# A change to a kernel

A Trainium2 kernel in raw Bass. Each change is traced through the code before it is run; then its result is given, and at the end why.

## The inputs

From the reference program:

~~~python
D_MODEL = 1024
BATCH = 1
SEQ = 256
DEPTH = 2
CHUNK = 64
N_A = DEPTH // 2
N_B = DEPTH - N_A
N_DENSE = (DEPTH + 1) // 2
N_MOE = DEPTH // 2
GMLP_CHUNK = 128
A_FFN = 6 * D_MODEL
A_HALF = A_FFN // 2
A_GROUPS = 8
A_GROUP_DIM = A_HALF // A_GROUPS
B_HEAD_DIM = 64
B_HEADS = D_MODEL // B_HEAD_DIM
Q_BLOCK = 128
D_FF = ((8 * D_MODEL // 3 + 255) // 256) * 256
N_EXPERTS = 8
TOP_K = 2
D_EXPERT = 7 * D_MODEL // 2
RMS_EPS = 1e-6
NEG_INF = -1e30
DEPTH_2 = 1
MIX_WIDTH = D_MODEL
ATT_HEADS = 8
ATT_HEAD_DIM = 64
ATT_W = ATT_HEADS * ATT_HEAD_DIM
ROPE_DIM = ATT_HEAD_DIM // 4
ROPE_THETA = 500000.0
MOBA_BLOCK = 256
MOBA_TOPK = 3
Q_BLOCK_2 = 64
MLSTM_HEADS = 4
MLSTM_QK_DIM = 64
MLSTM_V_DIM = 128
ML_QK_W = MLSTM_HEADS * MLSTM_QK_DIM
ML_V_W = MLSTM_HEADS * MLSTM_V_DIM
MLSTM_CHUNK = 64
D_FF_2 = 4 * D_MODEL
EPS = 1e-6
IN_SPLITS = (ATT_W, ATT_W, ATT_W, ML_QK_W, ML_QK_W, ML_V_W, ML_V_W, MLSTM_HEADS, MLSTM_HEADS)
_drawn_inputs = setup_inputs
def setup_inputs(seed=0):
    out = dict(first_inputs(seed))
    for name, value in second_inputs(seed + 1).items():
        if name != "x":
            out[name + "_2"] = value
    return out
def setup_inputs(seed=0):
    import zlib
    import numpy as np
    out = dict(_drawn_inputs(seed))
    spreads = {}
    factors = {'kv_norm_g': 8.0,
     'kv_b_f': 2.775,
     'k_norm_g': 2.831,
     'b_norm_g': 3.402,
     'q_norm_g': 8.0,
     'b_igate_2': 64.0,
     'g_mlstm_out_2': 66.917,
     'g_mix_post_2': 54.525,
     'g_mlp_pre_2': 55.826,
     'g_mlp_post_2': 84.64,
     'm_norm_g': 4.067}
    for name, (base, spread) in spreads.items():
        noise = np.random.default_rng([zlib.crc32(name.encode()), seed]).standard_normal(out[name].shape)
        drawn = base * np.exp(spread * noise) if base else spread * noise
        out[name] = __import__('jax').numpy.asarray(drawn.astype(out[name].dtype))
    for name, factor in factors.items():
        out[name] = (out[name] * factor).astype(out[name].dtype)
    return out
~~~

## The kernel

This version passes the check below. Parts that the changes do not touch are left out, as marked.

~~~python
from contextlib import ExitStack
import math
import numpy as np
import concourse.bass as bass
from concourse import mybir
ALU = mybir.AluOpType
ACT = mybir.ActivationFunctionType
F32 = mybir.dt.float32
I32 = mybir.dt.int32
U32 = mybir.dt.uint32
F32R = mybir.dt.float32r
AX_X = mybir.AxisListType.X
P = 128
S = 256
NT = S // P
D = 1024
KD = D // P
BANK = 512
SLAB = KD * BANK
SLOTS = 7
# ... lines 21 to 32 left out
HD = 64
AUG = HD + 2
KA, QA = 0, HEADS * AUG
VA, GA = 2 * HEADS * AUG, 2 * HEADS * AUG + D
ROW = GA + D
E = 8
D_EXP = 3584
UPS = D_EXP // BANK
DOWNS = D_EXP // (4 * P)
# ... lines 42 to 56 left out
UNITS_OF = [(kind, s, part) for kind, s in ORDER for part in range(UP_PARTS if kind == "up" else DOWN_PARTS)]
# ... lines 58 to 68 left out
QKVG = ("K", "Q", "V", "K", "Q", "V", "G", "G")
# ... lines 70 to 76 left out
    at = 16 * s + 4 * q + kk
# ... lines 78 to 132 left out
        self.eng, self.sem, self.n, self.offset = eng, sem, 0, 0
    def then(self, ins):
        ins.then_inc(self.sem, 1)
        self.n += 1
        self.eng.wait_ge(self.sem, self.offset + self.n)
def build(nc, t, out):
    with ExitStack() as ctx:
        def sb(name, shape, dt=F32):
            return ctx.enter_context(nc.sbuf_tensor(name, shape, dt))
        def sem(name):
            return ctx.enter_context(nc.semaphore(name))
        arena_at = -(-nc.sbuf_base // 32) * 32
        ctx.enter_context(nc.sbuf_tensor("arena", [P, SLOTS * SLAB + NT * ROW + 32 * S + KD * S + 8], F32))
# ... lines 146 to 157 left out
        work_all = place(NT * ROW, SLOTS * SLAB, "work_all", F32)
        work_r = place(NT * ROW, SLOTS * SLAB, "work_r", F32R)
        hT_at = SLOTS * SLAB + NT * ROW
        hT_all = place(32 * S, hT_at, "hT_all", F32)
        hT_hi_all = place(32 * S, hT_at, "hT_hi_all", F32R)
        xT_all = place(KD * S, hT_at + 32 * S, "xT_all", F32)
        xT_hi_all = place(KD * S, hT_at + 32 * S, "xT_hi_all", F32R)
        e_high = place(5 * UNIT, hT_at, "e_high", F32R)
        assert 5 * UNIT == 32 * S + KD * S
        h_all = sb("h_all", [P, NT * D])
        xn_all = sb("xn_all", [P, NT * D])
        ident = sb("ident", [P, P])
        causal = sb("causal", [P, S])
        upto = sb("upto", [P, P])
        ones = sb("ones", [P, P])
        iota = sb("iota", [P, P])
        gains = sb("gains", [P, 74])
        w_forget = sb("w_forget", [P, KD, HEADS])
        w_router = sb("w_router", [P, KD, E])
        w_if = sb("w_if", [P, KD, 2 * ML_H])
        b_forget = sb("b_forget", [P, HEADS])
        b_if = sb("b_if", [P, 2 * ML_H])
        stats = sb("stats", [P, 368])
        routing = sb("routing", [P, 160])
        cum = routing[:, 0:2 * HEADS]
# ... lines 183 to 190 stand in the diff
        G = [ctx.enter_context(nc.psum_tensor(f"G{i}", [P, BANK], F32)) for i in range(4)]
        SM = [ctx.enter_context(nc.psum_tensor(f"SM{i}", [P, BANK], F32)) for i in range(2)]
        T = [ctx.enter_context(nc.psum_tensor(f"T{i}", [P, BANK], F32)) for i in range(2)]
        hT = hT_all[:, :].rearrange("p (k s) -> p k s", s=S)
        work = work_all[:, :].rearrange("p (c n) -> p c n", c=NT)
        h = h_all[:, :].rearrange("p (c n) -> p c n", c=NT)
        xn = xn_all[:, :].rearrange("p (c n) -> p c n", c=NT)
        xT = xT_all[:, :].rearrange("p (k s) -> p k s", s=S)
        xT_hi = xT_hi_all[:, :].rearrange("p (k s) -> p k s", s=S)
        xT_lo = xT_lo_all[:, :].rearrange("p (k s) -> p k s", s=S)
        hT_hi = hT_hi_all[:, :].rearrange("p (k s) -> p k s", s=S)
        hT_lo = work_r[:, 0:32 * S].rearrange("p (k s) -> p k s", s=S)
        xT_sum = xT_sum_all[:, :].rearrange("p (k s) -> p k s", s=S)
        turned_p = xT_sum_all[:, 0:4 * S].rearrange("p (b s) -> p b s", b=4)
        aT_lo = work_r[:, :].rearrange("p (c n) -> p c n", c=NT)
        mixed_lo = hT_hi[:, KD:2 * KD, :]
        def p_of(u, nk):
            return xn_all[:, D + (u % 4) * S:D + (u % 4) * S + nk]
        ws_raw = hT_all[:, 24 * S:24 * S + GROUPS * P].rearrange("p (g j) -> p g j", g=GROUPS)
        x_scaled = hT_all[:, 0:KD * S].rearrange("p (k s) -> p k s", s=S)
        gain_rows = hT_all[0:74, 23 * S:23 * S + P]
        wsT = hT_all[:, 28 * S:28 * S + GROUPS * P]
        post_gain1 = work[:, 0, PROJ:PROJ + D]
        post_gain2 = ring[:, 6 * SLAB + KD * S:6 * SLAB + KD * S + D]
# ... lines 215 to 420 left out
        y_hi_ready = sem("y_hi_ready")
        y_lo_ready = sem("y_lo_ready")
        gather_full = sem("gather_full")
        gathered = [sem("gathered_s"), sem("gathered_v")]
        scatter_full = sem("scatter_full")
# ... lines 426 to 431 stand in the diff
        index_full = sem("index_full")
        index_ready = sem("index_ready")
        e_turned = sem("e_turned")
# ... lines 435 to 440 stand in the diff
        e_silu = work_all[:, 2560:3072]
        e_hid = work_all[:, 3072:4096].rearrange("p (b n) -> p b n", b=2)
        e_hT_hi = work_r[:, 4096:5120].rearrange("p (b n) -> p b n", b=2)
# ... lines 444 to 446 left out
        COLS = 2 * E + 1
        best = routing[:, 0:16].rearrange("p (c e) -> p c e", c=NT)
        row_gains = xn[:, 1, :]
        unused = work_all[:, 6144:6144 + D]
        top8 = routing[:, 16:32].rearrange("p (c e) -> p c e", c=NT)
        topi = routing[:, 32:48].rearrange("p (c e) -> p c e", c=NT)
        sel = routing[:, 48:64].rearrange("p (c e) -> p c e", c=NT)
        rank = routing[:, 64:64 + NT * COLS].rearrange("p (c e) -> p c e", c=NT)
        gate = routing[:, 100:100 + NT * COLS].rearrange("p (c e) -> p c e", c=NT)
        tmp8 = routing[:, 136:144]
        gap = routing[:, 144:146]
        g1 = routing[:, 146:148]
        g2 = routing[:, 148:150]
        total = routing[:, 150:151]
        roundsf = routing[:, 151:152]
# ... lines 462 to 481 left out
        def log_sigmoid(dve, V, steps, z, w, dst, ez_ready, ez1_ready, ln_ready, logf_ready, n, z_ready):
# ... lines 483 to 486 left out
            V.scalar_tensor_tensor(out=dst, in0=z, scalar=0.0, in1=w, op0=ALU.min, op1=ALU.subtract).then_inc(logf_ready, 1)
# ... lines 488 to 493 left out
        def e_consumed(eng, it, n):
            kind, s, part = UNITS_OF[n]
# ... lines 496 to 499 left out
            elif n < UNITS - 1:
                eng.wait_ge(down_used, it * (2 * DOWNS - 1) + (2 * s + part + 1))
# ... lines 502 to 509 left out
        def e_make_hi(act, it, n):
# ... lines 511 to 513 left out
            elif n >= LEAD:
                act.wait_ge(down_used, it * (2 * DOWNS - 1))
                act.wait_ge(y_full, it * 2)
            nc.scalar.copy(e_hi_unit(n), e_raw(n, e_arrived)).then_inc(e_hi, 1)
# ... lines 518 to 521 left out
        def expert_hidden_free(eng, it, p):
            if p >= 2:
                eng.wait_ge(down_used, it * (2 * DOWNS - 1) + 2 * (p - 1))
            elif p == 0:
                eng.wait_ge(y_full, it * 2)
            else:
                eng.wait_ge(down_used, it * (2 * DOWNS - 1))
        def second_head_copy(copy, mul, g, bank):
            if g < 12:
                dst = hT[0:HD, 2 * g:2 * g + 2, :]
# ... lines 532 to 538 left out
        def _(sp):
# ... lines 540 to 542 left out
            def qk_columns(s):
                what = QKVG[s]
# ... lines 545 to 572 left out
            def fill(e, n):
                kind, s, part = UNITS_OF[n]
# ... lines 575 to 624 left out
        def _(pool):
            steps = Steps(pool, pool_step)
            steps.then(nc.gpsimd.memset(ident[:, :], 0.0))
            nc.gpsimd.affine_select(out=ident[:, :], in_=ident[:, :], compare_op=ALU.not_equal, fill=1.0, base=0,
                                    pattern=[[-1, P]], channel_multiplier=1).then_inc(consts_ready, 1)
            steps.then(nc.gpsimd.memset(ones[:, :], 1.0))
            nc.gpsimd.affine_select(out=upto[:, :], in_=ones[:, :], compare_op=ALU.is_ge, fill=0.0, base=0,
                                    pattern=[[1, P]], channel_multiplier=-1).then_inc(consts_ready, 1)
            steps.then(nc.gpsimd.memset(causal[:, :], 0.0))
            nc.gpsimd.affine_select(out=causal[:, :], in_=causal[:, :], compare_op=ALU.is_ge, fill=MASKED, base=P,
                                    pattern=[[-1, S]], channel_multiplier=1).then_inc(consts_ready, 1)
            nc.gpsimd.iota(iota[:, :], pattern=[[1, P]], base=0, channel_multiplier=0,
                           allow_small_or_imprecise_dtypes=True).then_inc(consts_ready, 1)
# ... lines 638 to 654 left out
            pool.dma_start(w_forget[:, :, :], kv_w[:, :, 2 * D:2 * D + HEADS]).then_inc(small_landed, 16)
# ... lines 656 to 658 left out
            pool.dma_start(b_forget[:, :], t["kv_b_f"].rearrange("(a n) -> a n", a=1).to_broadcast([P, HEADS])
                          ).then_inc(small_landed, 16)
            pool.dma_start(b_if[:, 0:ML_H], t["b_igate_2"].to_broadcast([P, ML_H])).then_inc(small_landed, 16)
# ... lines 662 to 683 stand in the diff
            roots = [0]
            def take_root(w):
                roots[0] += 1
# ... lines 687 to 689 left out
            def odd_turn(tf, tc, g, copy):
                act.wait_ge(tf, g + 1)
                copy(T[1]).then_inc(tc[1], 1)
# ... lines 693 to 696 left out
            def high_turn(tf, g, c, gc):
                for j in range(2):
                    act.wait_ge(tf, g + j + 1)
                    at = slice(c * P, (c + 1) * P)
                    if gc is None:
                        ins = nc.scalar.copy(xT_hi[:, 4 * j:4 * j + 4, at], T[j][:, :].rearrange("p (k s) -> p k s", k=4))
                    else:
                        for k in range(4 * j, 4 * j + 4):
                            ins = nc.scalar.mul(xT_hi[:, k, at], T[j][:, k % 4 * P:(k % 4 + 1) * P], gains[:, gc + k:gc + k + 1])
# ... lines 706 to 713 left out
            def scaled_high(c):
                for j in range(2):
                    act.wait_ge(scaled_ready, 2 * c + j + 1)
                    at = slice(c * P, (c + 1) * P)
                    nc.scalar.copy(xT_hi[:, 4 * j:4 * j + 4, at], x_scaled[:, 4 * j:4 * j + 4, at]).then_inc(split_copied, 1)
# ... lines 719 to 730 left out
            def spatial_copies():
                act.wait_ge(turned, base + 2)
                for j in range(2):
                    nc.scalar.copy(wsT[:, j * BANK:(j + 1) * BANK], T[j][:, :]).then_inc(turned_copied[j], 1)
            def high_norm_copies(tf, base, gc):
                for j in range(4):
                    act.wait_ge(tf, base + j + 1)
                    if gc is None:
                        nc.scalar.copy(xT_hi_all[:, 2 * j * S:2 * (j + 1) * S], T[j % 2][:, :]).then_inc(split_copied, 1)
# ... lines 740 to 756 left out
            def hidden_high(tf, g, s, par, per, to=None):
                act.wait_ge(tf, g + 1)
                nc.scalar.copy((to or hT_hi)[:, s * per:(s + 1) * per, par * P:(par + 1) * P],
                               T[par][:, 0:per * P].rearrange("p (k s) -> p k s", k=per)).then_inc(split_copied, 1)
# ... lines 761 to 806 left out
            def qk_copy(s, c):
                n = 2 * s + c
                what, half = QKVG[s], QKVG[:s].count(QKVG[s])
# ... lines 810 to 812 left out
                if what in "KQ":
                    at = (KA if what == "K" else QA) + 8 * half * AUG
                    dst = work[:, c, at:at + 8 * AUG].rearrange("p (h e) -> p h e", e=AUG)[:, :, 0:HD]
# ... lines 816 to 820 left out
                elif what == "V":
                    nc.scalar.mul(work[:, c, VA + half * BANK:VA + (half + 1) * BANK], G[c][:, :], rstd[:, c:c + 1]).then_inc(qk.done, 1)
# ... lines 823 to 833 left out
            def step(u):
                w = u - 2
                if 0 <= w < 2 * HEADS:
# ... lines 837 to 841 left out
                    nc.scalar.copy(turned_p[:, w % 4, 0:nk], T[g % 2][:, 0:nk]).then_inc(turned_copied[g % 2], 1)
# ... lines 843 to 866 left out
            def gated_high(j):
                act.wait_ge(turned, base + j + 1)
                nc.scalar.copy(hT_hi[:, 2 * j:2 * j + 2, :], T[j % 2][:, :].rearrange("p (k s) -> p k s", k=2)).then_inc(split_copied, 1)
# ... lines 870 to 890 left out
            def gather_copy(it):
                for half in range(2):
                    act.wait_ge(gather_full, it * 2 + (half + 1))
                    nc.scalar.copy(xg_hi[:, half * BANK:(half + 1) * BANK], G[2 + half][:, :]).then_inc(gathered[0], 1)
            def e_turn(it, what):
                g = TURN_OF[what]
                act.wait_ge(e_turned, it * len(TURNS) + g + 1)
                if what == "route":
                    ins = nc.scalar.copy(routeT, T[1][:, 0:2 * P])
                else:
                    expert_hidden_free(act, it, what)
                    ins = nc.scalar.copy(e_hT_hi[:, what % 2, :], T[g % 2][:, :])
# ... lines 903 to 905 left out
            rounds = act.value_load(rounds_i[0:1, 0:1], min_val=1, max_val=2)
            with act.Fori(0, rounds * E) as it:
                for n in range(0, UNITS, 2):
                    kind, s, part = UNITS_OF[n]
                    for ahead in (n + LEAD, n + LEAD + 1):
                        e_make_hi(act, it, ahead)
                        if (kind, s, ahead) == ("down", DOWNS - 2, n + LEAD):
                            gather_copy(it + 1)
                            e_turn(it, DOWNS - 1)
                    if kind == "up" and part == 0 and s:
                        e_turn(it, s - 1)
                        if s == 1:
                            e_turn(it, "route")
                    if kind == "up" and part:
# ... lines 920 to 929 stand in the diff
            base += 4
            pr_base = base
            def pr_copy(s, c):
# ... lines 933 to 935 left out
                dst = work[:, c, s * BANK:(s + 1) * BANK]
                if s < pr.slabs - 1:
                    nc.scalar.mul(dst, G[c][:, :], rstd[:, c:c + 1]).then_inc(pr.done, 1)
                else:
                    act.wait_ge(half_rstd_ready, 2)
                    nc.scalar.activation(dst, G[c][:, :], ACT.Tanh, scale=half_rstd[:, c:c + 1]).then_inc(pr.done, 1)
            def turn2_copies(at):
                what = TURNS2_AT.get(at - 1, ("",))
                if what[0] == "h":
                    g = TURN2_NO["h", what[2]]
                    act.wait_ge(turned2, pr_base + g + 1)
                    second_head_copy(nc.scalar.copy, nc.scalar.mul, what[2], T[g % 2]).then_inc(turned2_copied[g % 2], 1)
                elif what[0] == "att":
                    g = TURN2_NO[what]
                    act.wait_ge(turned2, pr_base + g + 1)
                    nc.scalar.copy(hT_hi[:, 0:4, what[1] * P:(what[1] + 1) * P],
                                   T[g % 2][:, :].rearrange("p (k s) -> p k s", k=4)).then_inc(split_copied, 1)
            def step2(u):
                w = u - 2
                if 0 <= w < UNITS2:
# ... lines 956 to 959 left out
                    nc.scalar.copy(turned_p[:, w % 4, 0:nk], T[g % 2][:, 0:nk]).then_inc(turned2_copied[g % 2], 1)
# ... lines 961 to 1017 left out
            act.dma_start(post_gain2, t["g_mlp_post_2"].to_broadcast([P, D])).then_inc(post_landed[1], 16)
# ... lines 1019 to 1045 left out
        def _(pe):
# ... lines 1047 to 1081 left out
            def split_ready(n):
                if early(n):
                    pe.wait_ge(e_lo, rounds * (E * UNITS) + (n - MOE_AFTER + 1))
# ... lines 1085 to 1169 left out
            nc.tensor.transpose(SM[0][:, 0:KD], gain_rows[0:KD, :], ident[0:KD, 0:KD]).then_inc(gains_turned, 1)
# ... lines 1171 to 1207 left out
            nc.tensor.transpose(SM[0][:, 0:74], gain_rows[:, :], ident[0:74, 0:74]).then_inc(gains_turned, 1)
# ... lines 1209 to 1350 left out
            def router(c):
                for j in range(2):
                    pe.wait_ge(tc[j], base // 2 + c + 1)
                chunks(SM[c][:, 0:E], xT, c, w_router, E).then_inc(logits_full, 1)
# ... lines 1355 to 1363 left out
            nc.tensor.matmul(G[0][:, 0:E], upto[:, :], sel[:, 0, :], start=True, stop=True)
            nc.tensor.matmul(G[0][:, E:2 * E], ones[:, :], sel[:, 0, :], start=True, stop=False)
            pe.wait_ge(sel_ready, 2)
            nc.tensor.matmul(G[0][:, E:2 * E], upto[:, :], sel[:, 1, :], start=False, stop=True).then_inc(ranks_full, 1)
            nc.tensor.matmul(G[1][:, 0:E], ones[:, :], sel[:, 0, :], start=True, stop=False)
            nc.tensor.matmul(G[1][:, 0:E], ones[:, :], sel[:, 1, :], start=False, stop=True).then_inc(small_full, 1)
            def gather():
                for half in range(2):
                    for c in range(NT):
                        pe.wait_ge(xn_ready, half + 1 if c == 0 else half + 3)
                        for k in range(4 * half, 4 * half + 4):
                            ins = nc.tensor.matmul(G[2 + half][:, k % 4 * P:(k % 4 + 1) * P], xn[:, c, k * P:(k + 1) * P],
                                                   pick[:, c, :], start=(c == 0 and k % 4 == 0), stop=(c == NT - 1 and k % 4 == 3))
                    ins.then_inc(gather_full, 1)
            def next_tokens(it):
                pe.wait_ge(pick_ready, it + 2)
                pe.wait_ge(e_turned_lo, it * DOWNS + 2)
# ... lines 1381 to 1386 stand in the diff
                    ins = nc.tensor.transpose(G[2 + k // 4][:, k % 4 * P:(k % 4 + 1) * P], xn[:, 0, k * P:(k + 1) * P], ident[:, :])
                    if k % 4 == 3:
                        ins.then_inc(gather_full, 1)
            def scatter(c, full, banks):
                for b in range(2):
                    at = slice(b * BANK, (b + 1) * BANK)
                    nc.tensor.matmul(banks[b][:, :], routeT[:, c * P:(c + 1) * P], y_hi[:, at], start=True, stop=False)
                    nc.tensor.matmul(banks[b][:, :], routeT[:, c * P:(c + 1) * P], y_lo[:, at], start=False, stop=True
# ... lines 1395 to 1400 stand in the diff
                else:
                    if what == 3:
                        pe.wait_ge(index_ready, it + 1)
                    pe.wait_ge(up_read, it * UPS + what + 3)
                    blocks = [e_hid[:, what % 2, k * P:(k + 1) * P] for k in range(4)]
                if g == 3:
                    pe.wait_ge(e_turned_hi, it * len(TURNS) + 2)
                else:
                    pe.wait_ge(e_turned_lo, it * DOWNS + (0 if g < 2 else 1 if g == 2 else g - 2))
# ... lines 1410 to 1416 stand in the diff
            rounds = pe.value_load(rounds_i[0:1, 0:1], min_val=1, max_val=2)
            with pe.Fori(0, rounds * E) as it:
                for n, (kind, s, part) in enumerate(UNITS_OF):
                    w_hi, w_lo = e_hi_unit(n), e_raw(n, e_low)
                    if kind == "up":
# ... lines 1422 to 1426 left out
                        for kk in range(2):
                            k = 2 * part + kk
                            for b in range(2):
                                at = slice((2 * kk + b) * BANK, (2 * kk + b + 1) * BANK)
                                ins = three_products(G[2 * (s % 2) + b][:, :], xg_hi[:, k * P:(k + 1) * P],
# ... lines 1432 to 1442 stand in the diff
                                e_turn(it, "route")
                        if s == 3 and part == 2:
                            next_tokens(it)
                        if s == UPS - 1 and part == 3:
                            pe.wait_ge(up_read, it * UPS + (UPS - 2) + 3)
# ... lines 1448 to 1454 stand in the diff
                            pe.wait_ge(e_turned_lo, it * DOWNS + (s + 1))
                        final = s == DOWNS - 1 and part == 1
                        pe.wait_ge(e_lo, it * UNITS + (n + 1))
                        for kk in range(2):
                            k = 2 * part + kk
                            for b in range(2):
                                at = slice(kk * D + b * BANK, kk * D + (b + 1) * BANK)
                                ins = three_products(SM[b][:, :], e_hT_hi[:, s % 2, k * P:(k + 1) * P],
                                                     e_hT_lo[:, s % 2, k * P:(k + 1) * P], w_hi[:, at], w_lo[:, at],
                                                     s == 0 and k == 0, final and kk == 1)
                                if final and kk == 1:
                                    ins.then_inc(y_full, 1)
# ... lines 1467 to 1473 stand in the diff
            scatter(1, last_scatter, G[2:4])
            tf, tc = turned2, turned2_copied
            base = 0
            pe.wait_ge(e_turned_lo, rounds * (E * DOWNS))
# ... lines 1478 to 1480 left out
            def gate_logits():
                pe.wait_ge(sum_ready, 2)
                for c in range(NT):
                    ins = chunks(SM[0][:, c * 2 * ML_H:(c + 1) * 2 * ML_H], xT_sum, c, w_if, 2 * ML_H)
# ... lines 1485 to 1488 left out
            def turns2_at(at):
                what, *which = TURNS2_AT.get(at, ("",))
                for n in which:
                    if what == "att":
# ... lines 1493 to 1642 left out
        def _(dve):
# ... lines 1644 to 1647 left out
            def even_turn(tf, tc, g, copy):
                dve.wait_ge(tf, g + 1)
                copy(T[0]).then_inc(tc[0], 1)
# ... lines 1651 to 1661 left out
            def tile_rstd(c):
                var, r, near = variance[:, 0:1], rstd[:, c:c + 1], correction[:, 0:1]
                roots[0] += 1
                V.tensor_scalar(var, ss[:, c:c + 1], 1.0 / D, EPS, ALU.mult, ALU.add).then_inc(variance_ready, 1)
# ... lines 1666 to 1721 left out
            def hidden_low(tc, s, par, per, to=None):
# ... lines 1723 to 1727 left out
                dst = to if to is not None else hT_lo[:, at[0], at[1]]
                V.tensor_tensor(dst, src, high, ALU.subtract).then_inc(tc[par], 1)
# ... lines 1730 to 1732 left out
            def add_down(full, c):
                for b in (2 * c, 2 * c + 1):
                    dve.wait_ge(down_full, full + b + 1)
                    dst = h[:, c, (b % 2) * BANK:(b % 2 + 1) * BANK]
                    V.tensor_tensor(dst, dst, G[b][:, :], ALU.add).then_inc(h_ready, 1)
# ... lines 1738 to 1740 left out
            V.tensor_copy(gains[:, 0:KD], SM[0][:, 0:KD]).then_inc(gains_ready, 1)
# ... lines 1742 to 1748 left out
            def scaled_low(c):
                for j in range(2):
# ... lines 1751 to 1753 left out
                    V.tensor_tensor(xT_lo[:, 4 * j:4 * j + 4, at], x_scaled[:, 4 * j:4 * j + 4, at],
                                    xT_hi[:, 4 * j:4 * j + 4, at].bitcast(F32), ALU.subtract).then_inc(tc[j], 1)
# ... lines 1756 to 1802 left out
            for s in range(au.slabs):
# ... lines 1804 to 1808 left out
                for c in range(NT):
# ... lines 1810 to 1815 left out
                    V.tensor_tensor(mixed, SM[c][:, 0:GDIM], at, ALU.mult).then_inc(mixed_read, 1)
# ... lines 1817 to 1902 left out
            def head_norms(p):
# ... lines 1904 to 1910 left out
                if p == 0:
                    dve.wait_ge(small_full, 2)
                    V.tensor_copy(cum, SM[1][:, 0:2 * HEADS]).then_inc(sums_copied, 1)
# ... lines 1914 to 1933 left out
            def step(u):
# ... lines 1935 to 1942 left out
                if 0 <= w < 2 * HEADS:
# ... lines 1944 to 1947 left out
                    V.tensor_scalar(out_of(hd, q), SM[q][:, 0:HD], rinv[:, w:w + 1], 0.5, ALU.mult, ALU.mult).then_inc(att1.out_done, 1)
            def gate_half(half, c):
                dve.wait_ge(qk.done, 2 * (6 + half) + c + 1)
                dve.wait_ge(att1.out_done, 2 * 8 * (half + 1))
                dst = work[:, c, GA + half * BANK:GA + (half + 1) * BANK]
# ... lines 1953 to 1977 left out
            def gated_low2(j):
                high_parts[0] += 1
                dve.wait_ge(split_copied, high_parts[0])
                V.tensor_tensor(hT_hi[:, HEADS + 2 * j:HEADS + 2 * j + 2, :], T[j % 2][:, :].rearrange("p (k s) -> p k s", k=2),
                                hT_hi[:, 2 * j:2 * j + 2, :].bitcast(F32), ALU.subtract).then_inc(tc[j % 2], 1)
# ... lines 1983 to 1988 left out
            base += 4
            rest_low(bo)
# ... lines 1991 to 1999 stand in the diff
                even_turn(tf, tc, base + 2 * c, lambda bank: V.tensor_copy(
                    xT[:, 0:4, c * P:(c + 1) * P], bank[:, :].rearrange("p (k s) -> p k s", k=4)))
            def normed(c, half):
                at = slice(half * BANK, (half + 1) * BANK)
                V.scalar_tensor_tensor(out=xn[:, c, at], in0=h[:, c, at], scalar=rstd[:, c:c + 1], in1=row_gains[:, at],
                                       op0=ALU.mult, op1=ALU.mult).then_inc(xn_ready, 1)
            def choose(c):
                dve.wait_ge(logits_full, c + 1)
                logit = SM[c][:, 0:E]
# ... lines 2009 to 2011 left out
                steps.then(V.tensor_scalar(best[:, c, :], iota[:, 0:E], topi[:, c, 0:1], None, ALU.is_equal))
                V.scalar_tensor_tensor(out=sel[:, c, :], in0=iota[:, 0:E], scalar=topi[:, c, 1:2], in1=best[:, c, :],
# ... lines 2014 to 2026 left out
            V.tensor_tensor(gap, top8[:, :, 1], top8[:, :, 0], ALU.subtract).then_inc(gap_diff, 1)
# ... lines 2028 to 2030 left out
            def make_pick(it):
                for c in range(NT):
                    ins = V.tensor_scalar(pick[:, c, :], iota[:, :], 1.0, rank[:, c, bass.ds(it, 1)], ALU.add, ALU.is_equal)
                ins.then_inc(pick_ready, 1)
            def gather_copy(it):
                for half in range(2):
                    dve.wait_ge(gathered[0], it * 2 + (half + 1))
                    at = slice(half * BANK, (half + 1) * BANK)
                    V.tensor_tensor(xg_lo[:, at], G[2 + half][:, :], xg_hi[:, at].bitcast(F32), ALU.subtract
                                    ).then_inc(gathered[1], 1)
            def e_turn(it, p):
# ... lines 2042 to 2044 left out
                V.tensor_tensor(e_hT_lo[:, p % 2, :], T[g % 2][:, :], e_hT_hi[:, p % 2, :].bitcast(F32), ALU.subtract
                                ).then_inc(e_turned_lo, 1)
# ... lines 2047 to 2050 left out
            steps.then(V.tensor_reduce(total, G[1][:, 0:E], AX_X, ALU.max))
            steps.then(V.tensor_scalar(roundsf, total, float(P), 1.0, ALU.is_gt, ALU.add))
            steps.then(V.tensor_copy(rounds_i[:, 0:1], roundsf))
            steps.then(V.tensor_scalar(roundsf, roundsf, float(E), -1.0, ALU.mult, ALU.add))
            V.tensor_copy(rounds_i[:, 1:2], roundsf).then_inc(rounds_ready, 1)
            gather_copy(0)
            steps.then(V.tensor_scalar(rank[:, :, E:2 * E], rank[:, :, 0:E], float(-P), None, ALU.add))
# ... lines 2058 to 2060 left out
            steps.then(V.tensor_tensor(g2, gap, g1, ALU.mult))
            steps.then(V.tensor_tensor(g1, g1, g2, ALU.subtract))
            for c in range(NT):
# ... lines 2064 to 2073 stand in the diff
                    if (kind, s, part) == ("up", 4, 0):
                        dve.wait_ge(index_full, it + 1)
                        V.tensor_copy(token_of[:, :], T[0][:, 0:1]).then_inc(index_ready, 1)
                    for ahead in (n + LEAD, n + LEAD + 1):
                        e_make_lo(dve, it, ahead)
# ... lines 2079 to 2091 stand in the diff
                        dve.wait_ge(e_silu_ready, it * UPS + s + 1)
                        if s >= 2:
                            dve.wait_ge(e_turned, it * len(TURNS) + TURN_OF[s - 2] + 1)
                        else:
                            dve.wait_ge(e_turned, it * len(TURNS))
                        V.tensor_tensor(e_hid[:, s % 2, :], e_silu, G[2 * (s % 2) + 1][:, :], ALU.mult
                                        ).then_inc(up_read, 1)
# ... lines 2099 to 2108 stand in the diff
                    dst = h[:, c, b * BANK:(b + 1) * BANK]
                    V.scalar_tensor_tensor(out=dst, in0=(G[2 + b] if c else SM[b])[:, :], scalar=gate[:, c, bass.ds(rounds * E, 1)],
                                           in1=dst, op0=ALU.mult, op1=ALU.add).then_inc(h_ready, 1)
# ... lines 2112 to 2121 left out
            def gate_sums():
                dve.wait_ge(small_full, 4)
                for c in range(NT):
                    for to, at in ((gi, 0), (z2, ML_H)):
                        ins = V.scalar_tensor_tensor(out=to[:, c, :], in0=SM[0][:, 2 * ML_H * c + at:2 * ML_H * c + at + ML_H],
                                                     scalar=rstd[:, c:c + 1], in1=b_if[:, at:at + ML_H], op0=ALU.mult, op1=ALU.add)
                ins.then_inc(z_ready, 1)
            def gate_columns():
# ... lines 2130 to 2132 left out
                steps.then(V.tensor_copy(bsum, SM[1][:, 0:2 * ML_H]))
# ... lines 2134 to 2153 left out
            def turn2_copies(at):
                what = TURNS2_AT.get(at - 1, ("",))
                if what[0] == "h":
                    g = TURN2_NO["h", what[1]]
                    dve.wait_ge(tf, pr_base + g + 1)
                    second_head_copy(V.tensor_copy, lambda o, i_, s_: V.tensor_scalar(o, i_, s_, None, ALU.mult),
                                     what[1], T[g % 2]).then_inc(tc[g % 2], 1)
                elif what[0] == "att":
# ... lines 2162 to 2164 left out
                    V.tensor_tensor(mixed_lo[:, 0:4, c * P:(c + 1) * P], T[g % 2][:, :].rearrange("p (k s) -> p k s", k=4),
                                    hT_hi[:, 0:4, c * P:(c + 1) * P].bitcast(F32), ALU.subtract).then_inc(tc[g % 2], 1)
# ... lines 2167 to 2265 left out
            def post_norm(nth, gain, c):
# ... lines 2267 to 2276 left out
                V.tensor_scalar(var, ss[:, c:c + 1], 1.0 / D, EPS, ALU.mult, ALU.add).then_inc(variance_ready, 1)
# ... lines 2278 to 2283 left out
                for b in range(2):
                    dst = h[:, c, b * BANK:(b + 1) * BANK]
# ... lines 2286 to 2330 left out
~~~

## The check

Each version is built for the chip and then run in the instruction-level simulator with its race detector on. The run must end, and the outputs must be finite and agree with the reference within bounds. A version can fail by a data race, a semaphore race, a deadlock, NaN or inf, wrong values, a read of memory that it has not written, or a refusal by the build. The simulator fills memory that was never written with NaN and refuses most reads of bytes that still belong to an earlier tile.

## Change 1, to the kernel above

~~~diff
--- before.py
+++ after.py
@@ -183,8 +183,12 @@
         indices = sb("indices", [P, 2, 8], U32)
         rounds_i = sb("rounds_i", [P, 2], I32)
         pos_i = sb("pos_i", [P, NT], I32)
-        token = sb("token", [P, NT])
+        token_one = sb("token_one", [P, NT, 2])
+        token = token_one[:, :, 0]
         token_of = sb("token_of", [P, 1], U32)
+        spare_row, minus_spare, row_gate, sum_row = (routing[:, n:n + 1] for n in range(152, 156))
+        row_to = sb("row_to", [P, 1], U32)
+        sums = nc.dram_tensor("sums", (S + P, D), F32, kind="Internal").ap()
         saved_rows = nc.dram_tensor("saved_rows", (S, D), F32, kind="Internal").ap()
         turn_i = sb("turn_i", [P, NT * ROPE_HALF], I32)
         rope = sb("rope", [P, 8, NT * ROPE_HALF])
@@ -426,6 +430,13 @@
         scatter_added = sem("scatter_added")
         pick_ready = sem("pick_ready")
         token_ready = sem("token_ready")
+        gates_ready = sem("gates_ready")
+        slots_full = sem("slots_full")
+        slots_ready = sem("slots_ready")
+        sums_asked = sem("sums_asked")
+        sums_added = sem("sums_added")
+        sums_landed = sem("sums_landed")
+        sums_wanted = sem("sums_wanted")
         rows_saved = sem("rows_saved")
         rows_asked = sem("rows_asked")
         rows_landed = sem("rows_landed")
@@ -435,6 +446,9 @@
         e_turned_hi = sem("e_turned_hi")
         e_turned_lo = sem("e_turned_lo")
         y_hi = work_r[:, 0:D]
+        y_rows = work_all[:, 0:D]
+        y_taken = sem("y_taken")
+        row_step = sem("row_step")
         routeT = work_r[:, 1024:1280]
         pick = work_all[:, 1280:1536].rearrange("p (c s) -> p c s", c=NT)
         y_lo = work_r[:, 1536:2560]
@@ -662,22 +676,36 @@
             pool.dma_start(b_if[:, ML_H:2 * ML_H], t["b_fgate_2"].to_broadcast([P, ML_H])).then_inc(small_landed, 16)
             pool.dma_start(pos_i[:, :], t["positions_2"][0].rearrange("(c p) -> p c", p=P),
                           allow_slow_non_contiguous=True).then_inc(small_landed, 16)
-            nc.gpsimd.iota(token[:, :], pattern=[[P, NT]], base=0, channel_multiplier=1,
+            steps.then(nc.gpsimd.memset(token_one[:, :, :], 1.0))
+            nc.gpsimd.iota(token, pattern=[[P, NT]], base=0, channel_multiplier=1,
+                           allow_small_or_imprecise_dtypes=True).then_inc(token_ready, 1)
+            nc.gpsimd.iota(spare_row[:, :], pattern=[[0, 1]], base=S, channel_multiplier=1,
                            allow_small_or_imprecise_dtypes=True).then_inc(token_ready, 1)
             pool.wait_ge(att1.out_full, 2 * HEADS)
             pool.dma_start(row_gains, t["m_norm_g"].to_broadcast([P, D])).then_inc(row_gains_landed, 16)
             pool.wait_ge(xn_ready, 4)
             for c in range(NT):
                 pool.dma_start(saved_rows[c * P:(c + 1) * P, :], xn[:, c, :]).then_inc(rows_saved, 16)
-            pool.wait_ge(rows_saved, 16 * NT)
+            for c in range(NT):
+                pool.dma_start(sums[c * P:(c + 1) * P, :], h[:, c, :]).then_inc(rows_saved, 16)
+            pool.wait_ge(rows_saved, 32 * NT)
             pool.wait_ge(rounds_ready, 1)
             rounds = pool.value_load(rounds_i[0:1, 0:1], min_val=1, max_val=2)
             with pool.Fori(0, rounds * E) as it:
+                pool.wait_ge(y_taken, it * 2 + 2)
+                pool.wait_ge(slots_ready, it + 1)
+                pool.sem_inc(sums_asked, 1)
+                pool.indirect_dma_start(sums, bass.IndirectOffsetOnAxis(row_to[:, :], 0), y_rows, None, compute_op=ALU.add
+                                        ).then_inc(sums_added, 16)
                 pool.wait_ge(index_ready, it + 1)
                 pool.wait_ge(gather_full, it * 2 + 2)
                 pool.sem_inc(rows_asked, 1)
                 pool.indirect_dma_start(xn[:, 0, :], None, saved_rows, bass.IndirectOffsetOnAxis(token_of[:, :], 0)
                                         ).then_inc(rows_landed, 16)
+            pool.wait_ge(sums_added, rounds * (16 * E))
+            pool.sem_inc(sums_wanted, 1)
+            for c in range(NT):
+                pool.dma_start(h[:, c, :], sums[c * P:(c + 1) * P, :]).then_inc(sums_landed, 16)
         @block.scalar
         def _(act):
             steps = Steps(act, scalar_step)
@@ -920,10 +948,12 @@
                         act.wait_ge(up_full, it * UPS + s + 1)
                         act.wait_ge(up_read, it * UPS + s + 2)
                         nc.scalar.activation(e_silu, G[2 * (s % 2)][:, :], ACT.Silu).then_inc(e_silu_ready, 1)
-                act.wait_ge(scatter_full, it * 4 + 4)
+                act.wait_ge(sums_added, it * 16 + 16)
                 for b in range(2):
                     act.wait_ge(y_full, it * 2 + b + 1)
-                    nc.scalar.copy(y_hi[:, b * BANK:(b + 1) * BANK], SM[b][:, :]).then_inc(y_hi_ready, 1)
+                    nc.scalar.mul(y_rows[:, b * BANK:(b + 1) * BANK], SM[b][:, :], row_gate[:, 0:1]).then_inc(y_taken, 1)
+            for b in range(2):
+                nc.scalar.copy(y_hi[:, b * BANK:(b + 1) * BANK], SM[b][:, :]).then_inc(y_hi_ready, 1)
             base = 0
             norm(12, turned2, base, GC["pre2"])
             act.dma_start(post_gain1, t["g_mix_post_2"].to_broadcast([P, D])).then_inc(post_landed[0], 16)
@@ -1381,6 +1411,14 @@
                 for c in range(NT):
                     ins = nc.tensor.matmul(T[0][:, 0:1], pick[:, c, :], token[:, c:c + 1], start=(c == 0), stop=(c == NT - 1))
                 ins.then_inc(index_full, 1)
+            def row_slots(it):
+                pe.wait_ge(pick_ready, it + 1)
+                pe.wait_ge(e_turned_lo, it * DOWNS)
+                for c in range(NT):
+                    nc.tensor.matmul(T[0][:, 0:2], pick[:, c, :], token_one[:, c, :], start=(c == 0), stop=(c == NT - 1))
+                for c in range(NT):
+                    ins = nc.tensor.matmul(T[0][:, 2:3], pick[:, c, :], gate[:, c, bass.ds(it + 1, 1)], start=(c == 0), stop=(c == NT - 1))
+                ins.then_inc(slots_full, 1)
             def turn_rows(it):
                 pe.wait_ge(rows_landed, it * 16 + 16)
                 for k in range(KD):
@@ -1395,6 +1433,8 @@
                                      ).then_inc(full, 1)
             def e_turn(it, what):
                 g = TURN_OF[what]
+                if what == 0:
+                    pe.wait_ge(slots_ready, it + 2)
                 if what == "route":
                     pe.wait_ge(pick_ready, it + 1)
                     blocks = [pick[:, c, :] for c in range(NT)]
@@ -1410,7 +1450,8 @@
                 for n, src in enumerate(blocks):
                     ins = nc.tensor.transpose(T[g % 2][:, n * P:(n + 1) * P], src, ident[:, :])
                 ins.then_inc(e_turned, 1)
-            pe.wait_ge(token_ready, 1)
+            pe.wait_ge(token_ready, 2)
+            pe.wait_ge(gates_ready, 1)
             pe.wait_ge(pick_ready, 1)
             gather()
             pe.wait_ge(rounds_ready, 1)
@@ -1432,11 +1473,7 @@
                                                      xg_lo[:, k * P:(k + 1) * P], w_hi[:, at], w_lo[:, at], k == 0, k == KD - 1)
                         ins.then_inc(up_part_used if part < UP_PARTS - 1 else up_full, 1)
                         if s == 0 and part == 1:
-                            pe.wait_ge(y_lo_ready, it * 2 + 2)
-                            scatter(0, scatter_full, SM)
-                        if s == 0 and part == 3:
-                            pe.wait_ge(scatter_added, it * 4 + 2)
-                            scatter(1, scatter_full, SM)
+                            row_slots(it)
                         if part == 1 and s:
                             e_turn(it, s - 1)
                             if s == 1:
@@ -1448,7 +1485,7 @@
                             turn_rows(it)
                     else:
                         if s == 0 and part == 0:
-                            pe.wait_ge(scatter_added, it * 4 + 4)
+                            pe.wait_ge(y_taken, it * 2 + 2)
                         if s == DOWNS - 2 and part == 1:
                             e_turn(it, DOWNS - 1)
                         if part == 0:
@@ -1467,7 +1504,7 @@
                         if not final:
                             ins.then_inc(down_used, 1)
             for b in range(2):
-                pe.wait_ge(y_lo_ready, rounds * (2 * E) + 2)
+                pe.wait_ge(y_lo_ready, b + 1)
                 pe.wait_ge(gathered[b], rounds * (2 * E) + 2)
             pe.wait_ge(e_turned_hi, rounds * (E * len(TURNS)))
             scatter(0, last_scatter, SM)
@@ -1991,9 +2028,10 @@
             for c in range(NT):
                 steps.then(V.memset(rank[:, c, 2 * E:COLS], -1000.0))
             V.memset(gate[:, :, 0:1], 0.0)
-            V.memset(y_hi.bitcast(F32), 0.0)
-            V.memset(y_lo.bitcast(F32), 0.0).then_inc(y_lo_ready, 1)
-            V.memset(routeT.bitcast(F32), 0.0).then_inc(y_lo_ready, 1)
+            V.memset(y_rows, 0.0).then_inc(y_taken, 2)
+            dve.wait_ge(token_ready, 2)
+            V.tensor_scalar(minus_spare[:, :], spare_row[:, :], -1.0, None, ALU.mult)
+            V.tensor_copy(row_to[:, :], spare_row[:, :]).then_inc(slots_ready, 1)
             for n in range(LEAD):
                 e_make_lo(dve, 0, n)
             def router_copy(c):
@@ -2064,10 +2102,13 @@
                 steps.then(V.tensor_scalar(best[:, c, :], best[:, c, :], g1[:, c:c + 1], None, ALU.mult))
                 steps.then(V.scalar_tensor_tensor(out=gate[:, c, 1:E + 1], in0=sel[:, c, :], scalar=g2[:, c:c + 1], in1=best[:, c, :],
                                                   op0=ALU.mult, op1=ALU.add))
-            steps.then(V.tensor_copy(gate[:, :, E + 1:2 * E + 1], gate[:, :, 1:E + 1]))
+            V.tensor_copy(gate[:, :, E + 1:2 * E + 1], gate[:, :, 1:E + 1]).then_inc(gates_ready, 1)
             dve.wait_ge(rounds_ready, 1)
             rounds = dve.value_load(rounds_i[0:1, 0:1], min_val=1, max_val=2)
             V.memset(tmp8, 0.0).then_inc(up_read, 2)
+            def steps_loop(ins, it):
+                ins.then_inc(row_step, 1)
+                dve.wait_ge(row_step, it + 1)
             with dve.Fori(0, rounds * E) as it:
                 for n in range(0, UNITS, 2):
                     kind, s, part = UNITS_OF[n]
@@ -2079,13 +2120,13 @@
                         if (kind, s, ahead) == ("down", DOWNS - 2, n + LEAD):
                             e_turn(it, DOWNS - 1)
                             gather_copy(it + 1)
-                    if kind == "up" and s == 0:
-                        c = part // 2
-                        for b in range(2):
-                            dve.wait_ge(scatter_full, it * 4 + 2 * c + b + 1)
-                            dst = h[:, c, b * BANK:(b + 1) * BANK]
-                            V.scalar_tensor_tensor(out=dst, in0=SM[b][:, :], scalar=gate[:, c, bass.ds(it, 1)], in1=dst,
-                                                   op0=ALU.mult, op1=ALU.add).then_inc(scatter_added, 1)
+                    if (kind, s, part) == ("up", 1, 0):
+                        dve.wait_ge(slots_full, it + 1)
+                        dve.wait_ge(sums_added, it * 16 + 16)
+                        V.tensor_copy(row_gate[:, :], T[0][:, 2:3])
+                        steps_loop(V.scalar_tensor_tensor(out=sum_row[:, :], in0=T[0][:, 1:2], scalar=minus_spare[:, 0:1], in1=spare_row[:, :],
+                                                          op0=ALU.mult, op1=ALU.add), it)
+                        V.tensor_tensor(row_to[:, :], T[0][:, 0:1], sum_row[:, :], ALU.add).then_inc(slots_ready, 1)
                     if kind == "up" and part == 0 and s:
                         e_turn(it, s - 1)
                     if kind == "up" and part:
@@ -2099,10 +2140,11 @@
                         if s == 2:
                             dve.wait_ge(e_turned, it * len(TURNS) + TURN_OF["route"] + 1)
                             make_pick(it + 1)
-                for b in range(2):
-                    dve.wait_ge(y_hi_ready, it * 2 + b + 1)
-                    at = slice(b * BANK, (b + 1) * BANK)
-                    V.tensor_tensor(y_lo[:, at], SM[b][:, :], y_hi[:, at].bitcast(F32), ALU.subtract).then_inc(y_lo_ready, 1)
+            for b in range(2):
+                dve.wait_ge(y_hi_ready, b + 1)
+                at = slice(b * BANK, (b + 1) * BANK)
+                V.tensor_tensor(y_lo[:, at], SM[b][:, :], y_hi[:, at].bitcast(F32), ALU.subtract).then_inc(y_lo_ready, 1)
+            dve.wait_ge(sums_landed, 16 * NT)
             def last_added(c):
                 for b in range(2):
                     dve.wait_ge(last_scatter, 2 * c + b + 1)
~~~

### Trace

1. The hunks, in order.
- Allocation: `token` becomes a strided view of `token_one` [P, NT, 2]. `routing` columns 152 to 155 become `spare_row`, `minus_spare`, `row_gate`, `sum_row`. `row_to` (U32) and DRAM `sums` (384 x 1024) are new.
- Semaphores: `gates_ready`, `slots_full`, `slots_ready`, the `sums_*` set; then `y_taken`, `row_step`, with `y_rows` over the bytes of `y_hi`.
- Pool: memset, two iotas, `h` saved to `sums`, an accumulating indirect DMA per trip, `h` reloaded after the loop.
- ACT: the trip's end writes `y_rows` scaled by `row_gate`; the `y_hi` copies move after the loop.
- PE: `row_slots` into T[0]; `e_turn(it, 0)` waits `slots_ready`; the preamble waits `token_ready` 2 and `gates_ready` 1; in-loop scatters go; the first down product waits `y_taken`; the final `y_lo_ready` counts change.
- DVE: the initial memsets change; `gates_ready` is raised after the gate copy; the slot block at ("up", 1, 0) replaces the adds; `y_lo` moves after the loop, followed by a wait on `sums_landed`.

2. Token and spare columns. Pool runs `steps.then(memset(token_one))`, so the iota into column 0 starts after the ones land. Each iota raises `token_ready`, total 2, and both PE and DVE wait for 2. `spare_row` = 256 + p. DVE makes `minus_spare` and then `row_to`, raising `slots_ready` to 1. Columns 152 to 155 lie above `roundsf` at 151 and inside width 160; any other alias of `routing` would be in left-out lines.

3. Slot arithmetic. `T[0][:, 0:2]` receives token and occupancy. An occupied slot gives sum_row = -(256+p) + (256+p) = 0 and row_to = token. An empty slot gives row_to = 256+p. The indices within one DMA are therefore unique, which the Trainium skill requires of an accumulating scatter. The second group, `T[0][:, 2:3]`, starts with a flag that clears written-bits over the bank but keeps data, and the first group is finished by then. This closes.

4. Pool against ACT and DVE, trip by trip. Trip 0: `y_taken` is 2 from the memset and `slots_ready` is 1, so zeros are added to rows 256 to 383. DVE waits `sums_added` 16 before replacing `row_to`; ACT waits 16 before writing `y_rows`. Trip 1: `y_taken` needs 4 (two ACT increments) and `slots_ready` needs 2. Trip 15: 32 and 16; `sums_added` ends at 256. ACT's increments in trip 0 follow pool's DMA, so they cannot meet the wait for 2. Successive accumulates are serialised by `sums_added`, ACT and `y_taken`.

5. Are rows 256 to 383 of `sums` written before the accumulate reads them? Pool stores only `sums[c * P:(c + 1) * P, :]` for c = 0, 1, which is rows 0 to 255. An accumulate reads its destination, so trip 0 reads unwritten DRAM in the spare rows. Those rows are never loaded back into `h`, but the read remains a suspicion of class G or E if execution gets that far.

6. Is T[0] guarded? `row_slots` waits `e_turned_lo` at it*DOWNS, so all seven hidden turns of the earlier trip have been read. DVE reads T[0], raises `slots_ready` to it+2, and `e_turn(it, 0)` waits for exactly that. `row_gate` is covered by the same path: DVE's write, `slots_ready`, PE, `y_full`, then ACT. `sum_row` is read back after the `row_step` wait of it+1. These close.

7. SM. The first down product waits `y_taken` it*2+2, so ACT has emptied both banks of the earlier trip. After the loop ACT copies SM to `y_hi`, DVE forms `y_lo`, and PE waits `y_lo_ready` 1 then 2 before the scatter into SM. The final gate column, rounds*E, matches the last trip's `it + 1`.

8. The new preamble wait. PE runs, in order:
`pe.wait_ge(token_ready, 2)`, `pe.wait_ge(gates_ready, 1)`, `pe.wait_ge(pick_ready, 1)`, `gather()`.
The only increment of `gates_ready` is on DVE: `V.tensor_copy(gate[:, :, E + 1:2 * E + 1], ...).then_inc(gates_ready, 1)`. Can DVE reach it before PE runs `gather()`?

9. DVE's order in the printed code: `total`, `roundsf`, `rounds_i`, `.then_inc(rounds_ready, 1)`, then `gather_copy(0)`, then the shift of `rank`, `g2`, `g1`, the gate loop, and last the copy that raises `gates_ready`. With it = 0, `gather_copy` runs `dve.wait_ge(gathered[0], it * 2 + (half + 1))`, so half 0 waits for `gathered[0]` >= 1.

10. Who raises `gathered[0]`? ACT's `gather_copy` does, through `.then_inc(gathered[0], 1)`, after `act.wait_ge(gather_full, it * 2 + (half + 1))`, which is 1 on the first half. `gather_full` is raised by `gather()` and by `turn_rows` on PE. `turn_rows` sits inside the PE loop, after the preamble, so the first increment must come from `gather()`.

11. The cycle follows. PE stands at `gates_ready` >= 1 with value 0 and has not issued `gather()`. `gather_full` stays 0, ACT never raises `gathered[0]`, and DVE stands inside `gather_copy(0)` before the gate copy. Each engine runs its own stream in program order, so DVE cannot skip ahead to the gates. Before this change PE waited only on `token_ready` and `pick_ready` there, so the old order was open.

12. Could pool break the cycle? It raises none of `gates_ready`, `gathered[0]` or `gather_full`; its loop itself waits `gather_full`. No timing choice avoids the cycle, because all three waits are unconditional and precede the loop.

13. Weighing. The unwritten spare rows of step 5 would be read in the first trip of the pool loop. Pool may issue that accumulate even with PE stuck, since `y_taken`, `slots_ready` and `rounds_ready` are all raised before DVE enters `gather_copy(0)`. Whether reading those rows as an accumulate destination is reported is uncertain. The wait cycle among PE, ACT and DVE is certain on every schedule, and the run cannot end. The forecast is a deadlock in the preamble of the expert loop.

Verdict before the run: it deadlocks (chance of passing: 2 in 100).

### Result

The version deadlocked.

~~~text
DeadlockException: Deadlock detected!
simulate(): machine quiescent with 10 timeline(s) still parked — deadlock:
  Core 0: DVE waits for ACT, ACT waits for PE, PE waits for DVE.
  The program has branches, so an instruction said to be still to come may never run.
  Core 0: DVE is stuck at I-10868 (TensorTensor, kernel.py:2077): gathered_s (Sem228) is 0 and must be >= 1. ACT I-2769 (TensorCopy, kernel.py:922) would add 1, but ACT is stuck at it; 3 more instructions would add to it.
  Core 0: ACT is stuck at I-2769 (TensorCopy, kernel.py:922): gather_full (Sem227) is 0 and must be >= 1. PE I-7012 (Matmult, kernel.py:1405) would add 1, but comes 8 instructions after I-7003, where PE is stuck; 3 more instructions would add to it.
  Core 0: PE is stuck at I-7003 (EventSemaphore, just before kernel.py:1405): gates_ready (Sem234) is 0 and must be >= 1. DVE I-10890 (TensorCopy, kernel.py:2105) would add 1, but comes 12 instructions after I-10868, where DVE is stuck.
  Core 0: PL is stuck at I-1788 (EventSemaphore, just before kernel.py:703): index_ready (Sem245) is 0 and must be >= 1. DVE I-11072 (TensorCopy, kernel.py:2117) would add 1, but comes 94 instruc
~~~

## Trying a fix

Step 11 found this cycle: DVE at gathered_s (Sem228), ACT at gather_full (Sem227), PE at gates_ready (Sem234), each 0 and needing 1. The gates are first read by PE in row_slots, so their wait belongs after gather(). The message is cut inside the PL line.

~~~diff
--- before.py
+++ after.py
@@ -1452,7 +1452,7 @@
                 ins.then_inc(e_turned, 1)
             pe.wait_ge(token_ready, 2)
-            pe.wait_ge(gates_ready, 1)
             pe.wait_ge(pick_ready, 1)
             gather()
+            pe.wait_ge(gates_ready, 1)
             pe.wait_ge(rounds_ready, 1)
             rounds = pe.value_load(rounds_i[0:1, 0:1], min_val=1, max_val=2)
~~~

`gather()` now raises `gather_full` before PE waits for the gates, so ACT and then DVE can pass their first gather copies and DVE reaches the gate copy. `row_slots` still comes after the wait. Pool had already passed the first accumulate when it stopped at `index_ready`, so the unwritten spare rows look tolerated. The remaining risk is a race or a wrong value in the loop, which no run has reached. Chance of passing: 77 in 100.

The patched version failed with a data race.

~~~text
RaceCondition: Single-core race (core 0)
WRITE(work_r_60) without proper synchronization with prior op WRITE(work_all_59) which is Activation instruction #945, but this WRITE is only synchronized with Activation instructions through #942.
Prior Instruction I-3096 : ACT Activation wait:S[y_full]>=R[Activation_tmp_3093] out=[dt.float32@work_all_59_set:[[8320, 128], [1, 512]]] in=[dt.float32@SM0_set:[[512, 128], [1, 512]], 0, dt.float32@routing_set+154:[[160, 128], [1, 1]], 0] func=ActivationFunctionType.Identity  update:S[y_taken]++1
Current Instruction I-3105 : ACT TensorCopy out=[dt.float32r@work_r_60_set:[[8320, 128], [1, 512]]] in=[dt.float32@SM0_set:[[512, 128], [1, 512]]]  update:S[y_hi_ready]++1
~~~

### A second try, on top of the first

The first fault is gone: the expert loop now starts, and another fault that the deadlock hid shows. ACT #945 (I-3096) writes `y_rows` (work_all_59) and raises `y_taken`. I-3105 then writes `y_hi` (work_r_60) over the same bytes. The change moved that copy behind the loop with no wait, so ACT is synchronized with itself only through #942; program order is not completion. `sums_added` covers only the accumulate of the rows from the trip before. The last trip's two increments bring `y_taken` to 2 from the memset plus 2 for each of rounds * E trips. A repair can make ACT wait for that total before the first `y_hi` copy. One wait before the copies covers both halves and leaves the loop as it is. In the loop, pool's wait on `y_taken` and the `sums_added` it leads to already order successive `y_rows` writes.

~~~diff
--- before.py
+++ after.py
@@ -953,4 +953,5 @@
                     act.wait_ge(y_full, it * 2 + b + 1)
                     nc.scalar.mul(y_rows[:, b * BANK:(b + 1) * BANK], SM[b][:, :], row_gate[:, 0:1]).then_inc(y_taken, 1)
+            act.wait_ge(y_taken, rounds * (2 * E) + 2)
             for b in range(2):
                 nc.scalar.copy(y_hi[:, b * BANK:(b + 1) * BANK], SM[b][:, :]).then_inc(y_hi_ready, 1)
~~~

For one round the count is 16 + 2, for two 32 + 2, and both are exactly the increments raised, so the wait ends and orders both `y_rows` writes before the `y_hi` copies. It needs no other engine, so it adds no cycle. What stays open is the tail behind it: the reload of `h` from `sums`, the `y_lo` writes, and the numerical bounds on an accumulation in DRAM. Chance of passing: 82 in 100.

The patched version passed the check.

The runs confirm both waits: the first patch alone ended the deadlock, and with the second the check passes. It cures both faults and gives up no part of the change. The forecast's "It needs no other engine" is false: 2 of the count come from DVE's `V.memset(y_rows, 0.0).then_inc(y_taken, 2)`, raised before the expert loop. The spare rows of `sums` are still not written before the first accumulate reads them, and the patched version was not run on a chip.

## Why change 1 failed

The rule comes from the code and the first message: each engine's waits hold back its later instructions, so an increment placed behind a wait that depends on it never fires. Before the change PE waited there only on `token_ready` and `pick_ready`, and so reached `gather()`. A chip would hang too, since semaphore waits there are equally blocking and the Trainium skill lists unsatisfiable waits as a cause of hangs.

The second rule comes from the second message: two writes of ACT to the same bytes need a wait, a chain of waits through other engines, or an explicit drain, that orders the second after the first has completed, under whatever names the bytes are held. The race detector enforces this; what a chip would do without that order was not run. Before the change the printed loop wrote these bytes only as `y_hi`, once a trip, each time after `act.wait_ge(scatter_full, it * 4 + 4)`. That count came from PE's scatters, which read `y_hi` and had waited for `y_lo_ready`, so the earlier writes were already ordered.

The trace in hindsight. Steps 8 to 11 decided the first run. Step 5's doubt is settled for the simulator only: Pool was stuck at `index_ready`, past the accumulate of trip 0, with no complaint about the unwritten rows 256 to 383. The patched version does not write them before the first accumulate either, and it passes. What such a read does on a chip is not run, though those rows are never loaded back into `h`. Step 7 followed SM after the loop but did not test the overwriting of `y_rows` by `y_hi`, which share bytes. The second run shows that this needed a wait or an explicit drain of its own: with the deadlock gone, the race detector stopped there. Step 2 left other aliases of `routing` to left-out lines.

To carry over. When a change adds a wait ahead of a block that other engines wait for, follow the producer of that semaphore back through every earlier wait on its own engine, and through the engines that those waits depend on, and check that none needs the block now held back. When it gives bytes a second name or moves a write behind a loop, look for a wait, a chain of waits, or an explicit drain, that orders it after the last write under the other name, on the same engine too.
